# A change to a kernel

A Trainium2 kernel in raw Bass. Each change is traced through the code before it is run; then its result is given, and at the end why.

## The inputs

From the reference program:

~~~python
D_MODEL = 1024
BATCH = 1
SEQ = 256
DEPTH = 2
CTX_LEN = 256
GRID_W = 64
Q_BLOCK = 128
ROPE_THETA = 10000.0
EPS = 1e-6
F_GROUPS = 4
F_GROUP_DIM = 128
F_WIDTH = F_GROUPS * F_GROUP_DIM
MLA_HEADS = 8
MLA_Q_RANK = 256
MLA_KV_RANK = 256
MLA_NOPE_DIM = 64
MLA_ROPE_DIM = 32
MLA_QK_DIM = MLA_NOPE_DIM + MLA_ROPE_DIM
MLA_V_DIM = 64
MLA_WIDTH = MLA_HEADS * MLA_V_DIM
GQA_HEADS = 8
GQA_KV_HEADS = 2
GQA_GROUP = GQA_HEADS // GQA_KV_HEADS
GQA_HEAD_DIM = 64
GQA_WIDTH = GQA_HEADS * GQA_HEAD_DIM
GQA_KV_WIDTH = GQA_KV_HEADS * GQA_HEAD_DIM
N_BRANCHES = 3
D_FF = 4 * D_MODEL
N_MOD = 6
KV_COLS = MLA_KV_RANK + MLA_ROPE_DIM + 2 * GQA_KV_WIDTH
KV_SPLITS = (MLA_KV_RANK, MLA_KV_RANK + MLA_ROPE_DIM, MLA_KV_RANK + MLA_ROPE_DIM + GQA_KV_WIDTH)
REST_SPLITS = (F_WIDTH, F_WIDTH + MLA_Q_RANK, F_WIDTH + MLA_Q_RANK + GQA_WIDTH)
IN_COLS = KV_COLS + F_WIDTH + MLA_Q_RANK + GQA_WIDTH + N_BRANCHES * D_MODEL
D_FF_2 = 2816
NSA_HEADS = 8
NSA_GROUPS = 2
NSA_DH = 64
def setup_inputs(seed=0):
    out = dict(first_inputs(seed))
    for name, value in second_inputs(seed + 1).items():
        if name != "x":
            out[name + "_2"] = value
    return out
def setup_inputs(seed=0):
    import zlib
    import numpy as np
    out = dict(_drawn_inputs(seed))
    spreads = {}
    factors = {'ctx': 6.179,
     'b_ada': 4.541,
     'b_gate': 8.0,
     'mla_q_g': 8.0,
     'mla_kv_g': 8.0,
     'w_uq': 5.197,
     'w_uk': 5.846,
     'gqa_q_g': 8.0,
     'gqa_k_g': 8.0,
     'cmp_pos_k_2': 4.296,
     'gla_a_b_2': 2.969}
    for name, (base, spread) in spreads.items():
        noise = np.random.default_rng([zlib.crc32(name.encode()), seed]).standard_normal(out[name].shape)
        drawn = base * np.exp(spread * noise) if base else spread * noise
        out[name] = __import__('jax').numpy.asarray(drawn.astype(out[name].dtype))
    for name, factor in factors.items():
        out[name] = (out[name] * factor).astype(out[name].dtype)
    return out
~~~

## The kernel

This version passes the check below. Parts that the changes do not touch are left out, as marked.

~~~python
from contextlib import ExitStack, contextmanager
import concourse.bass as bass
from concourse import mybir
F32 = mybir.dt.float32
F32R = mybir.dt.float32r
ALU = mybir.AluOpType
ACT = mybir.ActivationFunctionType
AX = mybir.AxisListType.X
P = 128
D = 1024
KD = D // P
CTX, SEQ = 256, 256
TOK = CTX + SEQ
# ... lines 14 to 89 left out
    cols = np.tile(np.arange(grid_w), SEQ // grid_w).astype(np.float32)
# ... lines 91 to 131 left out
class Tally:
# ... lines 133 to 144 left out
    def next(self, name, n=1):
        self.count[name] = self.count.get(name, 0) + n
        return self.value(name)
    def take(self):
        b = self.bank
        self.bank = (b + 1) % BANKS
        return b, self.next(f"bank{b}")
    def again(self, b):
        return b, self.next(f"bank{b}")
    def last(self):
        b = (self.bank - 1) % BANKS
        return b, self.value(f"bank{b}")
# ... lines 157 to 173 left out
    def loop(self, reg, times, per):
# ... lines 175 to 181 left out
        before = dict(self.count)
# ... lines 183 to 185 left out
        added = {n: v - before.get(n, 0) for n, v in self.count.items() if v != before.get(n, 0)}
        assert added == per, {n: (added.get(n, 0), per.get(n, 0)) for n in {*added, *per}
                              if added.get(n, 0) != per.get(n, 0)}
        for n, v in per.items():
            self.count[n] = before.get(n, 0) + v * times
class Chip:
    def __init__(self, nc, ctx):
# ... lines 193 to 215 left out
        def kv_blocks(t, j):
            return t[:, at + j * blocks:at + (j + 1) * blocks].rearrange("p (j n) -> p j n", j=JP)
        self.kbuf = [kv_blocks(hbuf, x) for x in range(2)]
        self.kbuf_split = [(kv_blocks(hbuf_r, 2 + x), kv_blocks(hbuf_r, x)) for x in range(2)]
        self.const = sb("const", NCONST)
        self.vecT = sb("vecT", len(VEC_TILES) * P)
        self.mods = sb("mods", LAYERS * 2 * MODS)[:, :].rearrange("p (m s) -> p m s", s=2)
        self.silu_c = sb("silu_c", 2 * KD + 30)
        self.arena, self.arena_r = both("arena", ARENA)
        self.cmp_bias = sb("cmp_bias", 2 * HEADS * NCMP)[:, :].rearrange("p (q h n) -> p q h n", q=2, h=HEADS)
        hid_v, p_cmp = sb("hid_v", 2 * 2 * P), sb("p_cmp", 2 * HEADS * 32)
        self.hid_v = hid_v[:, :].rearrange("p (m g r n) -> p m g r n", m=2, g=2, r=4)
        self.p_cmp = p_cmp[:, :].rearrange("p (q h n) -> p q h n", q=2, h=HEADS)
        self.bias_row = self.arena[0:HEADS, BIAS_ROW:BIAS_ROW + 512]
        self.mod_rows = [hid_v[:, :], p_cmp[:, :]]
        self.stat = sb("stat", 64)
        self.rstd = sb("rstd", 40)
        self.ps = ctx.enter_context(nc.psum_tensor("ps", [P, BANKS, 512], F32))
        self.panel_landed = [sem(f"panel_landed{s}") for s in range(SLOTS)]
        self.hi_ready = [sem(f"hi_ready{s}") for s in range(SLOTS)]
        self.lo_ready = [sem(f"lo_ready{s}") for s in range(SLOTS)]
        self.panel_begun = sem("panel_begun")
        self.bank_done = [sem(f"bank_done{b}") for b in range(BANKS)]
        self.bank_read = [sem(f"bank_read{b}") for b in range(BANKS)]
        self.sem = {name: sem(name) for name in (
            "act_step", "dve_step",
            "const_in", "vec_in", "tok_in", "table_in", "neg_row", "silu_zero", "silu_plain", "row_out",
# ... lines 243 to 249 stand in the diff
            "oa_split", "rb_ready", "gate0_ready", "ob_squared", "ob_ready", "ob_rounded", "ob_split", "merged_plain",
            "merged_rounded", "merged")}
    def area(self, at, *dims, rounded=False):
        n = 1
        for d in dims:
            n *= d
        v = (self.arena_r if rounded else self.arena)[:, at:at + n]
        if len(dims) == 1:
            return v
        names = "abcd"[:len(dims)]
        return v.rearrange(f"p ({' '.join(names)}) -> p {' '.join(names)}", **dict(zip(names[1:], dims[1:])))
    def split(self, hi, lo, *dims):
        return self.area(hi, *dims, rounded=True), self.area(lo, *dims, rounded=True)
    def moved(self, result):
        return self.bank_read[result[0]], result[1]
    def col(self, name):
        at, n = CONST[name]
        return self.const[:, at:at + n]
    def vec(self, name, j):
        t, r, _ = VEC[name]
        return self.vecT[:, bass.ds(t * P + r + j, 1)]
class NormScratch:
    def __init__(self, base, nt):
        self.strips = base[:, 0:TOK]
        self.coef = base[:, TOK:TOK + 8 * nt].rearrange("p (t c) -> p t c", t=nt)
        self.tmp = [base[:, TOK + 32 + 4 * j:TOK + 32 + 4 * j + nt] for j in range(8)]
        self.mean_of = [base[:, TOK + 64 + j:TOK + 65 + j] for j in range(6)]
        self.means = base[:, TOK + 64:TOK + 70]
        self.ends = base[:, TOK + 72:TOK + 72 + 33 * nt].rearrange("p (t c) -> p t c", t=nt)
        self.gains = base[:, TOK + 204:TOK + 280]
def cut(v, *at):
    return v[0][at], v[1][at]
ALL = slice(None)
ARENA = 19456
CKV_HI, CKV_LO, CQ_HI, CQ_LO, VG, KG, QG, DFT1, KR, QR, QN, KN, FIN, OM, VM = (
    0, 1024, 2048, 3072, 4096, 4608, 5120, 7168, 7680, 8192, 9216, 11264, 13312, 15360, 17408)
PROB, PROBT, DIAG, ROT, OG = 0, 2048, 3072, 0, VM
SQ_CKV, SQ_CQ, SQ_QG, SQ_KG, STD_KV, STD_KG = OM, OM + 1024, VM, FIN + 1536, FIN + 512, FIN + 1024
FIN_HI, OM_HI, OG_HI, MIXED, TMP_M, GATES = DFT1, 0, 2048, QN, VG, FIN
MIXED_HI = 0
SQ, MEAN, STD, PLAIN = 0, 4096, 4608, 5120
HID, HID_HI, HID_SLOTS = 0, 4 * KD * TOK, 4
A2, A2_HI, SILU2, PLAIN2, SQ2, STD2 = 0, 5632, 11264, 12288, 16400, 18448
HQ_HI, HQ_LO = 1024, 3072
(QA, KSLC, KWIN, VSLC, VWIN, GA, KCMP, VCMP, HIDK, ALR, PCT, OA, PROB2, PROBT2, QB, KB, KIN, Z, T1, VB,
 RB, OB, DCH) = (0, 1024, 1280, 1536, 1792, 2048, 2112, 2128, 2256, 2320, 2576, 3088, 4112, 5648,
                 7184, 8208, 9232, 10256, 11280, 12304, 14352, 16400, 18704)
STATE, SQO, TAIL = PROB2, KB, OB
CAUSAL = DCH + 16
GATE1, OA_HI, OB_HI, MIXED2, MIXED2_HI = QA, GA, STATE + 1024, VB, RB
ENDS, SCRATCH_Y, NORM_SCRATCH = QN, 12288, 1024
XN, VN, TABLE, HOT, HOTC, BIAS_ROW = 0, 4096, 9216, 9344, 9856, VM
BIAS_TAKE = 14
SH1, SC1, G1, SH2, SC2, G2 = (KD * j for j in range(6))
HALVES = [(0, CTX), (CTX, TOK)]
N_VEC = len(VEC) + 2
PER_BANK = {f"bank{b}": 31 for b in range(BANKS)}
PER_LAYER = {**PER_BANK, "panel": PANELS_2, "squared": 3 * KD, "h_ready": 4 * KD, "act2_split": FT, "small_in": 48, "blocks_split": 2,
             "cmp_prob": 1, "nsa_prob": HEADS, "ob_squared": KD, "oa_split": 1, "ob_split": 2, "merged": 4}
def units(l):
    return [(kind, half, c, q) for kind in "mg" for half in ((0, 1) if l == 0 else (1,)) for c in range(HEADS // 2)
            for q in range(2)]
LAG = 2
GROUPS, LAST = ((1, 2, 4, 6, 8, 10, 11, 12, 19, 20, 22, 24, 26, 28), (1, 2, 4, 6, 11, 13)), (30, 14)
OPENED = (15, 16, 17, 18), (7, 8, 9, 10)
FOURIER = (32, 33), (16, 17)
ROUND = 16, 8
AHEAD = (13, 14, 15, 16, 28, 30, 32, 33), (5, 7, 8, 9, 13, 15, 16, 17)
def dft_steps(l):
    todo = [(half, g) for half in ((0, 1) if l == 0 else (1,)) for g in range(4)]
# ... lines 320 to 322 left out
def build(nc, W, out, scratch, copies):
    with ExitStack() as ctx:
        k = Chip(nc, ctx)
        S, ps, area = k.sem, k.ps, k.area
# ... lines 327 to 329 left out
        vg, fin = area(VG, 4, P), area(FIN, 4, TOK)
        qg, qn, qr = area(QG, 4, TOK), area(QN, 4, TOK), area(QR, 2, TOK)
# ... lines 332 to 335 left out
        dft1 = area(DFT1, 2, 2 * P)
# ... lines 337 to 346 left out
        branch_split = [k.split(hi, lo, 4, TOK) for hi, lo in ((FIN_HI, FIN), (OM_HI, OM), (OG_HI, OG))]
        mixed, mixed_split = area(MIXED, KD, TOK), k.split(MIXED_HI, MIXED, KD, TOK)
# ... lines 349 to 384 left out
        def gate(m):
            return area(GATES + m * TOK, TOK)
# ... lines 387 to 392 left out
        def _(sp):
# ... lines 394 to 516 left out
            def ffn(l, f):
                lay = bass.ds(l, 1)
                gate, up, down = (rows(W[f"{f}_w_{x}_2"][lay]) for x in ("gate", "up", "down"))
                def pair(c0, i=0, step=0):
                    for w in (up, gate):
                        s = slot()
                        load(s, [(at(s, 0, KD, 256), w[:, :, bass.ds(i * step + c0, 256)])])
# ... lines 524 to 592 left out
        def _(pe):
# ... lines 594 to 677 left out
            def first_norm(added):
                b = bank()
                for kt in range(KD):
                    pe.wait_ge(*k.moved(added[kt]))
# ... lines 682 to 787 left out
            def project(l, cols, behind=None):
                n = cols.stop - cols.start
                h, every = k.h, slice(0, TOK)
                if behind:
                    bs, part, scale = behind
# ... lines 793 to 859 left out
            def attention(l, cols):
# ... lines 861 to 869 left out
                for u in range(len(todo) + LAG):
# ... lines 871 to 921 left out
                    if u in FOURIER[l]:
                        w = view(panel(), 0, 4, 512)
                        if u == min(FOURIER[l]):
                            pe.wait_ge(S["branch_split"], T.next("branch_split", 4))
                        for m in (0, 2):
                            two_results(n, [tile(w, m + j, branch_split[0], cols) for j in range(2)])
# ... lines 928 to 942 left out
            def branches(l, cols):
                n = cols.stop - cols.start
                for c in range(2):
                    for g in range(1, 3):
                        for j in range(2):
                            w = view(panel(), 0, KD, 256)
                            two_results(n, [tile(w, m, k.h, cols) for m in range(2)])
                        w = view(panel(), 0, 4, 512)
                        if c == 0:
                            pe.wait_ge(S["branch_split"], T.next("branch_split"))
                        for m in (0, 2):
                            two_results(n, [tile(w, m + j, branch_split[g], cols) for j in range(2)])
            def mix_out(cols):
                n = cols.stop - cols.start
                scratch = norm_scratch(cols, False)
                done = []
                for j in range(3):
                    w = view(panel(), 0, KD, 256)
                    bs = [bank() for _ in range(2)]
                    for kt in range(KD):
                        if j == 0 and kt % 2 == 0:
                            pe.wait_ge(S["mixed_split"], T.next("mixed_split"))
                        mms = abreast([ps[:, b, 0:n] for b in bs],
                                      [tile(w, m, mixed_split, cols)[kt:kt + 1] for m in range(2)], kt == 0, kt == KD - 1)
                    for b, mm in zip(bs, mms):
                        mm.then_inc(k.bank_done[b], 1)
                        done.append((b, T.value(f"bank{b}")))
                    if j == 1:
                        shift(done[0:2], cols)
                        mean = T.last()
                        gain_sums(scratch.gains)
                b = bank()
                sums = T.last()
                weighted(b, range(4), cols, scratch.gains, mean)
                w = view(panel(), 0, KD, 256)
                for m in range(2):
                    result(n, tile(w, m, mixed_split, cols))
                    weighted(b, (4 + 2 * m, 5 + 2 * m), cols, scratch.gains, mean)
                return coefficients(cols, sums, scratch, 4)
            def mlp(l, cols, behind):
# ... lines 983 to 987 left out
                bs, part, scale = behind
# ... lines 989 to 994 left out
                for kt in range(4 * KD - HID_SLOTS):
                    if kt % 2 == 0:
                        w = view(panel(), 0, 2, D)
                    pe.wait_ge(S["hid_split"], T.next("hid_split"))
# ... lines 999 to 1010 left out
                for m in range(KD):
                    for j in range(2):
# ... lines 1013 to 1018 left out
                        for i in range(2):
                            kt = 4 * KD - HID_SLOTS + 2 * j + i
                            if m == 0:
                                pe.wait_ge(S["hid_split"], T.next("hid_split"))
# ... lines 1023 to 1063 left out
            behind = None
            for l in range(LAYERS):
# ... lines 1066 to 1069 left out
                ckv, cq = project(l, cols, behind)
                sums(cols)
                rope(heads(cols, ckv, cq))
                attention(l, cols)
                branches(l, cols)
                behind = mlp(l, cols, mix_out(cols))
            for kt in range(3, KD):
                behind[1](kt)
# ... lines 1078 to 1349 left out
        def _(pool):
            T = Tally()
            def low():
                s, _, _ = T.panel()
                pool.wait_ge(k.hi_ready[s], T.split_rounds(s))
                for c0 in range(0, SLOT, SLOT // 4):
                    part = slice(c0, c0 + SLOT // 4)
                    ins = pool.tensor_tensor(k.ring_lo[s][:, part], k.ring[s][:, part], k.ring_hi[s][:, part], ALU.subtract)
# ... lines 1358 to 1369 left out
        def _(act):
            T = Tally()
            def skip(n):
                for _ in range(n):
                    T.take()
                return T.last()
# ... lines 1376 to 1470 left out
            def project(l, cols, behind=None):
                n = cols.stop - cols.start
                if behind:
                    tiles, (scale, _) = behind
# ... lines 1475 to 1485 left out
                if not behind:
# ... lines 1487 to 1543 left out
            def attention(l, cols):
# ... lines 1545 to 1554 left out
                for u in range(len(todo) + LAG):
# ... lines 1556 to 1596 left out
                    if u in OPENED[l]:
                        for m in (gates, gates + 1):
                            b, v = T.take()
                            act.wait_ge(k.bank_done[b], v)
                            act.activation(mixed[:, m, cols], ps[:, b, 0:n_cols], ACT.Sigmoid,
# ... lines 1602 to 1604 left out
                        act.wait_ge(*k.moved(mixed_in))
                    if 0 <= u - ROUND[l] < 4:
                        g = u - ROUND[l]
                        act.activation(branch_split[0][0][:, g, cols], fin[:, g, cols], ACT.Copy) \
                            .then_inc(S["branch_rounded"], 1)
                    if u in FOURIER[l]:
                        skip(4)
                    if u in AHEAD[l] and u not in OPENED[l]:
                        split()
                    if pv_opens(u, todo):
                        attended = skip(1)
                return attended
            def branches(l, cols, attended):
                n = cols.stop - cols.start
                act.wait_ge(*k.moved(attended))
                for x, x_split in zip(branch[1:], branch_split[1:]):
                    act.activation(x_split[0][:, :, cols], x[:, :, cols], ACT.Copy).then_inc(S["branch_rounded"], 1)
                for c in range(2):
                    for g in range(1, 3):
                        for j in range(3):
                            split()
                            if j == 2:
                                continue
                            for m in (2 * j, 2 * j + 1):
                                used = (T.bank + 4) % BANKS
                                act.wait_ge(k.bank_read[used], T.value(f"bank{used}"))
                                b, v = T.take()
                                act.wait_ge(k.bank_done[b], v)
# ... lines 1633 to 1648 stand in the diff
                skip(4)
                mean = T.take()
                skip(3)
                sums = T.take()
                skip(2)
                squares(range(4), cols, mean)
                split()
                squares((4, 5), cols, mean)
                split()
                squares((6, 7), cols, mean)
                return coefficients(cols, sums, norm_scratch(cols, False), 4)
            def mlp(l, cols, behind):
                hid, _, hid_hi = hidden(l)
                tiles, (scale, _) = behind
                T.again(scale)
                def rectified(j, b, v):
                    act.wait_ge(k.bank_done[b], v)
                    act.activation(relu(l, j), ps[:, b, 0:TOK if l == 0 else SEQ], ACT.Relu).then_inc(S["relu_ready"], 1)
                def up(panels=range(4)):
                    for j in panels:
                        split()
                        for m in range(2):
                            used = (T.bank + BANKS - HID_SLOTS) % BANKS
                            act.wait_ge(k.bank_read[used], T.value(f"bank{used}"))
                            rectified(2 * j + m, *T.take())
                for j in range(4):
                    if j == 2:
                        split()
# ... lines 1677 to 1683 left out
                def rounded(kt):
                    act.activation(hid_hi[:, kt % HID_SLOTS, :], hid[:, kt, :], ACT.Copy).then_inc(S["hid_rounded"], 1)
# ... lines 1686 to 1691 left out
                    act.wait_ge(k.bank_read[used], T.value(f"bank{used}"))
                    rounded(kt)
                for m in range(2):
                    rectified(4 * KD - 2 + m, *T.take())
                split()
                for kt in range(2, 4 * KD):
                    if kt >= HID_SLOTS:
                        act.wait_ge(S["hid_used"], T.next("hid_used"))
                    else:
                        used = (T.bank + BANKS - HID_SLOTS + kt) % BANKS
                        act.wait_ge(k.bank_read[used], T.value(f"bank{used}"))
                    rounded(kt)
                    if kt % 2 == 1:
                        split()
                root_table()
                skip(KD)
                mean = T.take()
                sums = T.take()
                if l == 0:
                    skip(1)
                squares(range(KD), cols, mean)
                return coefficients(cols, sums, norm_scratch(cols, l == 1), 4 if l == 0 else 0)
            behind = None
            for l in range(LAYERS):
                cols = slice(0 if l == 0 else CTX, TOK)
                halves, mod = (0, 1) if l == 0 else (1,), l * MODS
                if l == 0:
                    first_norm(plain, modulated(SC1, SH1, (0, 1)))
# ... lines 1720 to 1727 stand in the diff
                    modulate_tokens(plain, cols, modulated(MODS + SC1, MODS + SH1, halves), behind[1])
            def rounded(gain, hi, ready="h_rounded", tiles=None):
                for kt in range(KD):
                    if ready == "y_ready":
                        if kt == KD - 1:
                            act.wait_ge(*k.moved(behind[1]))
                        else:
                            act.wait_ge(S["y_ready"], T.next("y_ready"))
                    elif tiles is None:
                        b = (T.bank + kt) % BANKS
                        act.wait_ge(k.bank_read[b], T.value(f"bank{b}"))
                    else:
                        if kt % 2 == 0:
                            split()
                        act.wait_ge(*k.moved(tiles[kt]))
                    act.activation(hi[:, kt, :], y[:, kt, :], ACT.Identity, scale=gain(kt)).then_inc(S["final_ready" if ready == "final_ready" else "h_rounded"], 1)
                    act.activation(area(SQ2, KD, SEQ)[:, kt, :], y[:, kt, :], ACT.Square).then_inc(S["squared"], 1)
            def gained(name, l):
                return lambda kt: k.vec(name, l * KD + kt)
            def deviation():
                b, v = T.take()
                act.wait_ge(k.bank_done[b], v)
                act.activation(rstd2, ps[:, b, 0:SEQ], ACT.Sqrt, scale=1.0 / D, bias=eps).then_inc(k.bank_read[b], 1)
            def ffn(panels_after):
                def pair(j, two, first=False):
                    split()
                    skip(2)
                    if first:
# ... lines 1756 to 1762 left out
                    act.activation(act2_split[0][:, two, :], act2[:, two, :], ACT.Copy).then_inc(S["act2_rounded"], 1)
# ... lines 1764 to 1771 left out
            def in_projections():
# ... lines 1773 to 1783 left out
                two = lambda b: ps[:, b, 0:2 * P].rearrange("p (t c) -> p t c", t=2)
# ... lines 1785 to 1793 left out
                for key, value in ((kslc, vslc), (kwin, vwin)):
# ... lines 1795 to 1800 left out
                    act.activation(value, two(b), ACT.Copy).then_inc(k.bank_read[b], 1)
# ... lines 1802 to 1925 left out
            def merge(l):
# ... lines 1927 to 1934 left out
                for j in range(4):
                    split()
                    skip(2)
                    two = slice(2 * j, 2 * j + 2)
                    act.wait_ge(S["merged_plain"], T.next("merged_plain"))
                    act.activation(mixed2_split[0][:, two, :], gate1[:, two, :], ACT.Copy).then_inc(S["merged_rounded"], 1)
# ... lines 1941 to 1962 left out
        def _(dve):
            T = Tally()
            def skip(n):
                for _ in range(n):
                    T.take()
                return T.last()
# ... lines 1969 to 1982 left out
            def modulation(group, b, v):
# ... lines 1984 to 1987 left out
                dve.tensor_tensor(k.mods[:, four, :], ps[:, b, 0:8].rearrange("p (m s) -> p m s", s=2),
                                  over(bias.unsqueeze(2), [P, 4, 2]), ALU.add).then_inc(k.bank_read[b], 1)
                dve.wait_ge(*k.moved((b, v)))
            def scales(rows, step="dve_step"):
                for sc in rows:
                    ins = dve.tensor_scalar(k.mods[:, sc:sc + KD, :], k.mods[:, sc:sc + KD, :], 1.0, None, ALU.add)
                ins.then_inc(S[step], 1)
                dve.wait_ge(S[step], T.next(step))
# ... lines 1996 to 2016 left out
            def first_norm(dst):
# ... lines 2018 to 2023 left out
                for kt in range(KD):
                    dve.tensor_tensor(dst[:, kt, :], k.xT[:, kt, :], mean, ALU.subtract).then_inc(S["centred"], 1)
# ... lines 2026 to 2038 left out
            def low_half(kt, cols):
                dve.wait_ge(S["h_rounded"], T.next("h_rounded"))
                dve.tensor_tensor(k.h[1][:, kt, cols], plain[:, kt, cols], k.h[0][:, kt, cols],
                                  ALU.subtract).then_inc(S["h_ready"], 1)
# ... lines 2043 to 2056 left out
            def gain_means(scratch, b, v):
                means, mean_of = scratch.means, scratch.mean_of
                dve.wait_ge(k.bank_done[b], v)
                dve.tensor_reduce(means, ps[:, b, 0:6 * KD].rearrange("p (k c) -> p c k", c=6), AX, ALU.add) \
                    .then_inc(k.bank_read[b], 1)
                dve.wait_ge(*k.moved((b, v)))
                dve.tensor_scalar(means, means, 1.0 / D, None, ALU.mult).then_inc(S["dve_step"], 1)
# ... lines 2064 to 2066 left out
                dve.scalar_tensor_tensor(mean_of[4], mean_of[5], mean_of[5], mean_of[4], ALU.mult, ALU.subtract) \
                    .then_inc(S["dve_step"], 1)
                dve.wait_ge(S["dve_step"], T.next("dve_step"))
                dve.tensor_scalar(mean_of[4], mean_of[4], -1.0, EPS, ALU.mult, ALU.add).then_inc(S["dve_step"], 1)
                dve.wait_ge(S["dve_step"], T.next("dve_step"))
            def shifted(m, b, v, cols, residual_of, tiles):
# ... lines 2073 to 2075 left out
                ins = dve.scalar_tensor_tensor(x, ps[:, b, 0:cols.stop - cols.start], -1.0 / (tiles * P), x, ALU.mult, ALU.add)
                ins.then_inc(S["shifted"], 1)
                return ins
            def coefficients(cols, scratch, tiles):
# ... lines 2080 to 2091 left out
                if tiles:
                    dve.tensor_tensor(outer, minus_m, minus_m, ALU.mult)
                    dve.scalar_tensor_tensor(gm, minus_m, mean_of[1], coef[:, :, 3], ALU.mult, ALU.add)
                    dve.scalar_tensor_tensor(gb, minus_m, mean_of[3], coef[:, :, 5], ALU.mult, ALU.add)
                    dve.scalar_tensor_tensor(q, minus_m, mean_of[2], coef[:, :, 4], ALU.mult, ALU.add) \
                        .then_inc(S["dve_step"], 1)
                    dve.wait_ge(S["dve_step"], T.next("dve_step"))
                    dve.tensor_tensor(var, coef[:, :, 6], outer, ALU.subtract).then_inc(S["var_ready"], 1)
                    dve.tensor_tensor(q, q, minus_m, ALU.mult)
                    dve.tensor_tensor(tmp[5], gm, gm, ALU.mult)
                    dve.scalar_tensor_tensor(gb, gm, mean_of[0], gb, ALU.mult, ALU.add).then_inc(S["dve_step"], 1)
                    dve.wait_ge(S["dve_step"], T.next("dve_step"))
                    dve.tensor_tensor(q, q, coef[:, :, 7], ALU.add).then_inc(S["dve_step"], 1)
                    dve.wait_ge(S["dve_step"], T.next("dve_step"))
                    dve.tensor_tensor(q, q, tmp[5], ALU.subtract).then_inc(S["dve_step"], 1)
                    dve.wait_ge(S["dve_step"], T.next("dve_step"))
                    dve.wait_ge(S["std_ready"], T.next("std_ready"))
                    dve.scalar_tensor_tensor(coef[:, :, 2], std, mean_of[5], gm, ALU.mult, ALU.add).then_inc(S["rows_ready"], 1)
                    dve.scalar_tensor_tensor(tmp[6], std, mean_of[4], gb, ALU.mult, ALU.add).then_inc(S["dve_step"], 1)
                    dve.wait_ge(S["dve_step"], T.next("dve_step"))
                    dve.tensor_tensor(tmp[6], tmp[6], std, ALU.mult).then_inc(S["dve_step"], 1)
                    dve.wait_ge(S["dve_step"], T.next("dve_step"))
                    dve.tensor_tensor(outer, tmp[6], q, ALU.add).then_inc(S["var_ready"], 1)
# ... lines 2115 to 2119 left out
                else:
                    dve.tensor_tensor(outer, minus_m, minus_m, ALU.mult).then_inc(S["dve_step"], 1)
                    dve.wait_ge(S["dve_step"], T.next("dve_step"))
                    dve.tensor_tensor(var, coef[:, :, 6], outer, ALU.subtract).then_inc(S["var_ready"], 1)
# ... lines 2124 to 2127 left out
            def applied(name, l, cols, parts, scale, out, ready, low):
                n = cols.stop - cols.start
                done = []
                for i in range(KD + 2):
                    if i < KD:
# ... lines 2133 to 2135 left out
                        dve.scalar_tensor_tensor(x, x, k.vec(f"{name}_g", l * KD + i), ps[:, b, 0:n], ALU.mult, ALU.add) \
# ... lines 2137 to 2157 left out
            def project(l, cols, behind=None):
                if behind:
                    tiles, _, (scale, _) = behind
# ... lines 2161 to 2163 left out
                def latent(j, x_split, name, cs, tile=None):
                    b, v = tile or T.take()
                    dve.wait_ge(S["latent_rounded"], T.next("latent_rounded"))
                    dve.scalar_tensor_tensor(x_split[1][:, j, cs], ps[:, b, 0:cs.stop - cs.start], k.vec(name, 2 * l + j),
                                             x_split[0][:, j, cs], ALU.mult, ALU.subtract).then_inc(k.bank_read[b], 1)
                for j in range(2):
                    latent(j, ckv_split, "mla_kv_g", slice(0, TOK), tiles[j])
                if behind:
# ... lines 2172 to 2191 left out
            def rope():
# ... lines 2193 to 2202 left out
                for j, (name, x) in enumerate(todo):
                    ins = dve.tensor_tensor(x[:, CTX:TOK], x[:, CTX:TOK], area(ROT + j * SEQ, SEQ), ALU.add)
                ins.then_inc(S["roped"], 1)
            def attention(l, cols):
# ... lines 2207 to 2211 left out
                def moved(u):
                    kind, half, c, q = todo[u]
                    b, n = out_of
                    dve.wait_ge(k.bank_done[b], n)
                    o = om if kind == "m" else og
                    dve.tensor_copy(o[:, c, slice(*HALVES[half])], ps[:, b, 0:SEQ]).then_inc(k.bank_read[b], 1)
# ... lines 2218 to 2239 left out
                for u in range(len(todo) + LAG):
# ... lines 2241 to 2261 left out
                        dve.tensor_copy(dft1, ps[:, b, :].rearrange("p (t c) -> p t c", t=2)).then_inc(k.bank_read[b], 1)
                        second = True
                    if u in OPENED[l]:
                        opened += [T.take() for _ in range(2)]
                    if 0 <= u - ROUND[l] < 4:
                        hi, lo = branch_split[0]
                        g = u - ROUND[l]
                        dve.wait_ge(S["branch_rounded"], T.next("branch_rounded"))
                        dve.tensor_tensor(lo[:, g, cols], fin[:, g, cols], hi[:, g, cols], ALU.subtract) \
                            .then_inc(S["branch_split"], 1)
                    if u in FOURIER[l]:
                        for m in range(4):
                            m += 4 * (u == FOURIER[l][1])
                            dve.wait_ge(*k.moved(opened[m]))
                            b, v = T.take()
                            dve.wait_ge(k.bank_done[b], v)
                            dve.tensor_tensor(mixed[:, m, cols], mixed[:, m, cols], ps[:, b, 0:n_cols], ALU.mult) \
                                .then_inc(k.bank_read[b], 1)
                    if pv_opens(u, todo):
                        out_of = T.take()
                moved(len(todo) - 1)
                scales((l * MODS + SC2,) + ((MODS + SC1,) if l == 0 else ()))
            def branches(l, cols):
                n = cols.stop - cols.start
                if l == 0:
                    x = k.xT[:, :, cols]
                    dve.tensor_scalar(x, x, ALPHA, None, ALU.mult)
                for part, x_split in zip(branch[1:], branch_split[1:]):
# ... lines 2290 to 2319 stand in the diff
                    x = k.xT[:, tile, c0:c1]
                    ins = dve.scalar_tensor_tensor(x, ps[:, b, c0 - cols.start:c1 - cols.start],
                                                   k.mods[:, g + tile, s:s + 1], x, ALU.mult, ALU.add)
                return ins
            behind = None
            for l in range(LAYERS):
                cols = slice(0 if l == 0 else CTX, TOK)
                n = cols.stop - cols.start
                halves = (0, 1) if l == 0 else (1,)
                mod = l * MODS
                if l == 0:
                    first_norm(plain)
                project(l, cols, behind)
                sums(l)
                heads()
                rope()
                attention(l, cols)
                branches(l, cols)
                scratch = norm_scratch(cols, False)
                tiles = [T.take() for _ in range(4)]
                mean, gains = T.take(), T.take()
                tiles += [T.take() for _ in range(2)]
                skip(1)
                tiles += [T.take() for _ in range(2)]
                def added(m, g):
                    b, v = tiles[m]
                    dve.wait_ge(k.bank_done[b], v)
                    residual(m, b, cols, halves, g).then_inc(k.bank_read[b], 1)
                for m in range(2):
                    added(m, mod + G1)
                gain_powers("ln1", l, scratch)
                for m in range(2, 4):
                    added(m, mod + G1)
# ... lines 2353 to 2355 left out
                for m in range(4, 6):
                    added(m, mod + G1)
                for m in range(4, 6):
                    shifted(m, *mean, cols, tiles, 2)
                for m in range(6, KD):
                    added(m, mod + G1)
                    if m == KD - 1:
                        dve.wait_ge(*k.moved(tiles[m]))
                        x = k.xT[:, m, cols]
                        dve.scalar_tensor_tensor(x, ps[:, mean[0], 0:n], -1.0 / (2 * P), x, ALU.mult, ALU.add) \
# ... lines 2366 to 2372 left out
                def squared(j, o, tile=None):
                    b, v = tile or T.take()
                    dve.wait_ge(S["relu_ready"], T.next("relu_ready"))
# ... lines 2376 to 2381 left out
                with dve.Fori(0, 2) as i, T.loop(i, 2, {"tiles": 8, "relu_ready": 8}):
                    for j in range(8):
                        squared(j, hid[:, bass.ds(i * 8 + (8 + j), 1), :].rearrange("p o n -> p (o n)"))
                def low(kt):
                    dve.wait_ge(S["hid_rounded"], T.next("hid_rounded"))
                    dve.tensor_tensor(hid_lo[:, kt, :], hid[:, kt, :], hid_hi[:, kt % HID_SLOTS, :], ALU.subtract) \
                        .then_inc(S["hid_split"], 1)
# ... lines 2389 to 2403 left out
                for m in range(KD + 1):
                    if m < KD:
                        added(m, mod + G2)
# ... lines 2407 to 2413 left out
                dve.scalar_tensor_tensor(x, ps[:, mean[0], 0:n], -1.0 / P, x, ALU.mult, ALU.add) \
                    .then_inc(k.bank_read[mean[0]], 1)
                behind = coefficients(cols, scratch, 4 if l == 0 else 0)
                _, parts, scale = behind
                if l == 0:
                    applied("ln2", l, cols, parts, scale, plain, "scaled", lambda kt: low_half(kt, cols))
                else:
                    def first_remainder(kt):
                        dve.wait_ge(S["h_rounded"], T.next("h_rounded"))
                        dve.scalar_tensor_tensor(k.h2[1][:, kt, :], y[:, kt, :], k.vec("ffn1_norm_2", kt), k.h2[0][:, kt, :],
                                                 ALU.mult, ALU.subtract).then_inc(S["h_ready"], 1)
# ... lines 2425 to 2434 left out
            def remainders(kts, gain, x_split):
                for kt in kts:
                    dve.wait_ge(S["h_rounded"], T.next("h_rounded"))
                    dve.scalar_tensor_tensor(x_split[1][:, kt, :], y[:, kt, :], gain(kt), x_split[0][:, kt, :],
                                             ALU.mult, ALU.subtract).then_inc(S["h_ready"], 1)
            def residuals(scale, gain, x_split):
                for m in range(KD):
                    b, v = T.take()
                    dve.wait_ge(k.bank_done[b], v)
                    dve.scalar_tensor_tensor(y[:, m, :], ps[:, b, 0:SEQ], scale, y[:, m, :], ALU.mult, ALU.add) \
# ... lines 2445 to 2453 left out
            def parts(x, hi, lo):
                dve.tensor_scalar(hi, x, 1.0, None, ALU.mult).then_inc(S["dve_step"], 1)
                dve.wait_ge(S["dve_step"], T.next("dve_step"))
                return dve.tensor_tensor(lo, x, hi, ALU.subtract)
            def ffn(gain, x_split):
                def pair(j, two, first=False):
# ... lines 2460 to 2462 left out
                    x, s = act2[:, two, :], area(SILU2, 2, 2, SEQ)[:, j % 2]
# ... lines 2464 to 2470 left out
                    dve.tensor_tensor(act2_split[1][:, two, :], x, act2_split[0][:, two, :], ALU.subtract) \
# ... lines 2472 to 2477 left out
            def in_projections(l):
# ... lines 2479 to 2482 left out
                for kt in range(KD + 2):
# ... lines 2484 to 2486 left out
                    if kt >= 2:
                        dve.wait_ge(S["h_rounded"], T.next("h_rounded"))
                        dve.tensor_tensor(k.h2[1][:, kt - 2, :], plain2[:, kt - 2, :], k.h2[0][:, kt - 2, :], ALU.subtract) \
# ... lines 2490 to 2494 left out
                for x, name in enumerate(("cmp_pos_k_2", "cmp_pos_v_2")):
                    t, r, _ = VEC[name]
                    for g in range(2):
                        b, v = T.take()
                        dve.wait_ge(k.bank_done[b], v)
                        for half in range(2):
                            at = slice(HD * half, HD * half + HD)
                            src = ps[at, b, 0:SEQ].rearrange("p (n j e) -> p e j n", j=JP // 2, e=2)
                            for s in range(2):
                                pos = k.vecT[at, bass.ds(l * JP + (t * P + r + s * JP // 2), JP // 2)]
                                ins = dve.tensor_tensor(
                                    k.kbuf[x][at, s * JP // 2:(s + 1) * JP // 2, g * NCMP:(g + 1) * NCMP], src[:, half, :, s:s + NCMP],
                                    over(pos.unsqueeze(2), [HD, JP // 2, NCMP]), ALU.add)
# ... lines 2508 to 2511 left out
                for h in range(GH):
                    b, v = T.take()
                    dve.wait_ge(k.bank_done[b], v)
                    dve.tensor_scalar(z[:, h, :], ps[:, b, 0:SEQ], k.vec("gla_a_b_2", l * GH + h), None,
                                      ALU.add) \
# ... lines 2517 to 2520 left out
                dve.scalar_tensor_tensor(z, z, 0.0, t1, ALU.min, ALU.subtract).then_inc(S["dve_step"], 1)
                dve.wait_ge(S["dve_step"], T.next("dve_step"))
                flat = lambda v: v.rearrange("p h t -> p (h t)")
                dve.tensor_tensor_scan(flat(t1), chain, flat(z), 0.0, ALU.mult, ALU.add) \
# ... lines 2525 to 2527 left out
                dve.tensor_tensor(chunks(tail), over(chunks(t1)[:, :, CHUNK - 1:CHUNK], [P, GH * NCH, CHUNK]),
                                  chunks(t1), ALU.subtract).then_inc(S["decay_ready"], 1)
# ... lines 2530 to 2554 left out
            def sparse_attention():
                pc = k.p_cmp[:, :, :, 0:NCMP]
                for a in range(2):
                    b, v = T.take()
                    dve.wait_ge(k.bank_done[b], v)
                    dve.tensor_tensor(pc[:, :, 4 * a:4 * a + 4, :],
                                      ps[:, b, 0:8 * NCMP].rearrange("p (q c n) -> p q c n", q=2, c=4),
                                      k.cmp_bias[:, :, 4 * a:4 * a + 4, :], ALU.add) \
# ... lines 2563 to 2566 left out
                dve.tensor_reduce(st, pc, AX, ALU.max).then_inc(S["dve_step"], 1)
                dve.wait_ge(S["dve_step"], T.next("dve_step"))
                dve.tensor_tensor(pc, pc, over(st.unsqueeze(3), wide), ALU.subtract).then_inc(S["cmp_max"], 1)
                heads3 = ga.rearrange("p q (h b) -> p q h b", b=3)
                def compressed():
                    dve.wait_ge(S["cmp_exp"], T.next("cmp_exp"))
                    dve.tensor_reduce(st, pc, AX, ALU.add).then_inc(S["dve_step"], 1)
# ... lines 2574 to 2576 left out
                    dve.tensor_tensor(st, st, heads3[:, :, :, 0], ALU.mult).then_inc(S["dve_step"], 1)
# ... lines 2578 to 2583 left out
                def moved(u):
                    b, n = out_of[u // 2]
                    dve.wait_ge(k.bank_done[b], n)
                    return dve.tensor_copy(oa[:, u // 2, :], ps[:, b, 0:SEQ]).then_inc(k.bank_read[b], 1)
                def scores(u):
                    c, q = u // 2, u % 2
                    n = (q + 1) * P
                    for a in range(2):
                        b, v = T.take()
                        dve.wait_ge(k.bank_done[b], v)
                        dve.tensor_tensor(prob2[q][:, a], ps[:, b, 0:2 * n].rearrange("p (j t) -> p j t", j=2),
                                          over(k.bias[:, c + 4 * a, 2 * P - n:2 * P].unsqueeze(1), [P, 2, n]),
                                          ALU.add) \
# ... lines 2597 to 2600 left out
                def probabilities(u):
# ... lines 2602 to 2606 left out
                    two = sums.rearrange("p (a j) -> p a j", a=2)
                    dve.tensor_tensor(two, two, heads3[:, q, c:c + 5:4, 1:3], ALU.mult).then_inc(S["dve_step"], 1)
# ... lines 2609 to 2631 left out
            def linear_attention(l):
# ... lines 2633 to 2640 left out
                for n in range(NCH - 1):
                    for hp in range(2):
                        b, v = T.take()
                        dve.wait_ge(k.bank_done[b], v)
                        two = state[:, n, 2 * hp:2 * hp + 2, :]
                        kv = ps[:, b, :].rearrange("p (h c) -> p h c", h=2)
                        if n == 0:
                            ins = dve.tensor_copy(two, kv)
                        else:
                            for j in range(2):
                                h = 2 * hp + j
                                ins = dve.scalar_tensor_tensor(two[:, j, :], state[:, n - 1, h, :], dch[:, h, n:n + 1],
                                                               kv[:, j, :], ALU.mult, ALU.add)
# ... lines 2654 to 2657 left out
                dve.tensor_tensor(oa_split[1], oa, oa_split[0], ALU.subtract).then_inc(S["oa_split"], 1)
# ... lines 2659 to 2665 left out
            def merge(l):
# ... lines 2667 to 2670 left out
                for hp in range(2):
                    two, four = slice(2 * hp, 2 * hp + 2), slice(4 * hp, 4 * hp + 4)
                    dve.wait_ge(*k.moved(stds[hp]))
                    dve.reciprocal(t1[:, two, :], t1[:, two, :]).then_inc(S["dve_step"], 1)
                    dve.wait_ge(S["dve_step"], T.next("dve_step"))
                    heads = ob[:, four, :].rearrange("p (h v) t -> p h v t", v=2)
                    dve.tensor_tensor(heads, heads, over(t1[:, two, :].unsqueeze(2), [P, 2, 2, SEQ]), ALU.mult) \
# ... lines 2678 to 2684 left out
                    dve.tensor_tensor(ob_split[1][:, four, :], ob[:, four, :], ob_split[0][:, four, :], ALU.subtract) \
                        .then_inc(S["ob_split"], 1)
                skip(2)
                for j in range(4):
                    two = slice(2 * j, 2 * j + 2)
# ... lines 2690 to 2695 left out
                    dve.tensor_tensor(gate1[:, two, :], gate1[:, two, :], gate0[:, two, :], ALU.add) \
                        .then_inc(S["merged_plain"], 1)
                    dve.wait_ge(S["merged_rounded"], T.next("merged_rounded"))
                    dve.tensor_tensor(mixed2_split[1][:, two, :], gate1[:, two, :], mixed2_split[0][:, two, :],
                                      ALU.subtract).then_inc(S["merged"], 1)
# ... lines 2701 to 2723 left out
def kernel(**inputs):
# ... lines 2725 to 2731 left out
    for name, a in arrays.items():
        feed[f"in_{name}"] = a
        W[name] = nc.dram_tensor(f"in_{name}", a.shape, mybir.dt.from_np(a.dtype), kind="ExternalInput").ap()
    out = nc.dram_tensor("out", (1, SEQ, D), F32, kind="ExternalOutput").ap()
    scratch = nc.dram_tensor("bias_by_distance", (HEADS, 512), F32, kind="Internal").ap()
# ... lines 2737 to 2740 left out
~~~

## The check

Each version is built for the chip and then run in the instruction-level simulator with its race detector on. The run must end, and the outputs must be finite and agree with the reference within bounds. A version can fail by a data race, a semaphore race, a deadlock, NaN or inf, wrong values, a read of memory that it has not written, or a refusal by the build. The simulator fills memory that was never written with NaN and refuses most reads of bytes that still belong to an earlier tile.

## Change 1, to the kernel above

~~~diff
--- before.py
+++ after.py
@@ -243,7 +243,7 @@
             "row_copied", "bias_in", "final_ready", "first_rows", "last_rows", "out_done",
             "y_ready", "feature_rows_in", "gains_ready", "shifted", "var_ready", "std_ready", "rows_ready", "centred", "squared", "scaled", "h_plain", "h_rounded", "h_ready",
             "mods_ready", "squared_qk", "normed", "latent_rounded", "rstd_ready", "roped", "row_max", "prob_ready",
-            "branch_rounded", "branch_split", "gated", "mixed_rounded", "mixed_split", "relu_ready", "hid_rounded", "hid_split",
+            "branch_rounded", "branch_split", "mixed_rounded", "mixed_split", "relu_ready", "hid_rounded", "hid_split",
             "hid_used",
             "silu_ready", "act2_plain", "act2_rounded", "act2_split", "blocks_split", "small_in", "minus_abs_z", "log1p_ready", "decay_ready", "edecay",
             "cmp_max", "cmp_exp", "cmp_prob", "nsa_max", "nsa_exp", "nsa_prob", "oa_rounded",
@@ -1633,16 +1633,18 @@
                                 act.activation(gate(m)[:, cols], ps[:, b, 0:n], ACT.Sigmoid,
                                                bias=k.vec("b_gate", (l * 3 + g) * KD + 4 * c + m)).then_inc(k.bank_read[b], 1)
                         if (c, g) == (1, 2):
-                            mixed_half(0, cols)
-                        skip(4)
-            def mixed_half(c, cols):
-                act.wait_ge(S["gated"], T.next("gated", 4))
+                            mixed_half(0, cols, summed)
+                        summed = [T.take() for _ in range(4)]
+                return summed
+            def mixed_half(c, cols, summed):
                 for j in range(2 * c, 2 * c + 2):
+                    for tile in summed[2 * (j % 2):2 * (j % 2) + 2]:
+                        act.wait_ge(*k.moved(tile))
                     two = slice(2 * j, 2 * j + 2)
                     act.activation(mixed_split[0][:, two, cols], mixed[:, two, cols], ACT.Copy) \
                         .then_inc(S["mixed_rounded"], 1)
-            def mix_out(l, cols):
-                mixed_half(1, cols)
+            def mix_out(l, cols, summed):
+                mixed_half(1, cols, summed)
                 split()
                 split()
                 root_table()
@@ -1720,8 +1722,8 @@
                 project(l, cols, behind)
                 sums(cols)
                 heads(cols)
-                branches(l, cols, attention(l, cols))
-                behind = mix_out(l, cols)
+                summed = branches(l, cols, attention(l, cols))
+                behind = mix_out(l, cols, summed)
                 modulate_tokens(plain, cols, modulated(mod + SC2, mod + SH2, halves), behind[1])
                 behind = mlp(l, cols, behind)
                 if l == 0:
@@ -2290,30 +2292,33 @@
                     dve.wait_ge(S["branch_rounded"], T.next("branch_rounded"))
                     dve.tensor_tensor(x_split[1][:, :, cols], part[:, :, cols], x_split[0][:, :, cols], ALU.subtract) \
                         .then_inc(S["branch_split"], 1)
-                tm = area(TMP_M, TOK)[:, cols]
+                added = {}
                 for c in range(2):
                     for g in range(1, 3):
                         skip(4)
                         if (c, g) == (1, 2):
                             mixed_low(0, cols)
+                            mixed_low(1, cols)
                         for t in range(4):
                             m = mixed[:, 4 * c + t, cols]
                             b, v = T.take()
                             dve.wait_ge(k.bank_done[b], v)
                             dve.wait_ge(*k.moved(((b + 4) % BANKS, T.value(f"bank{(b + 4) % BANKS}"))))
-                            dve.tensor_tensor(tm, gate(t)[:, cols], ps[:, b, 0:n], ALU.mult) \
-                                .then_inc(k.bank_read[b], 1)
-                            dve.wait_ge(*k.moved(T.last()))
-                            step = "dve_step" if g == 1 else "gated"
-                            dve.tensor_tensor(m, m, tm, ALU.add).then_inc(S[step], 1)
-                            dve.wait_ge(S[step], T.next(step))
-                mixed_low(1, cols)
-            def mixed_low(c, cols):
-                for j in range(2 * c, 2 * c + 2):
-                    two = slice(2 * j, 2 * j + 2)
-                    dve.wait_ge(S["mixed_rounded"], T.next("mixed_rounded"))
-                    dve.tensor_tensor(mixed_split[1][:, two, cols], mixed[:, two, cols], mixed_split[0][:, two, cols],
-                                      ALU.subtract).then_inc(S["mixed_split"], 1)
+                            dve.tensor_tensor(ps[:, b, 0:n], gate(t)[:, cols], ps[:, b, 0:n], ALU.mult) \
+                                .then_inc(S["dve_step"], 1)
+                            if g == 2:
+                                dve.wait_ge(*k.moved(added[4 * c + t]))
+                            dve.wait_ge(S["dve_step"], T.next("dve_step"))
+                            dve.tensor_tensor(m, m, ps[:, b, 0:n], ALU.add).then_inc(k.bank_read[b], 1)
+                            added[4 * c + t] = b, v
+                            if (c, g, t) == (1, 2, 2):
+                                mixed_low(2, cols)
+                mixed_low(3, cols)
+            def mixed_low(j, cols):
+                two = slice(2 * j, 2 * j + 2)
+                dve.wait_ge(S["mixed_rounded"], T.next("mixed_rounded"))
+                dve.tensor_tensor(mixed_split[1][:, two, cols], mixed[:, two, cols], mixed_split[0][:, two, cols],
+                                  ALU.subtract).then_inc(S["mixed_split"], 1)
             def residual(tile, b, cols, halves, g):
                 for s in halves:
                     c0, c1 = HALVES[s]
~~~

### Trace

1. The diff, hunk by hunk.
 - Semaphore list: "gated" is removed.
 - ACT `branches`: `skip(4)` becomes `summed = [T.take() for _ in range(4)]`, returned at the end. `mixed_half(0, cols, summed)` is called before the reassignment at (1, 2).
 - ACT `mixed_half`: one `gated` wait of 4 becomes two `bank_read` waits before each `j`.
 - ACT `mix_out` and the layer loop pass `summed` through.
 - DVE `branches`: `tm` (TMP_M in SBUF) is dropped. The product is written in place to `ps[:, b, 0:n]` with `dve_step`, and the add reads it and increments `bank_read[b]`. `added` records (b, v). `mixed_low` now takes one `j`, and the calls move to 0 and 1 at (1, 2), 2 after t = 2 of (1, 2), and 3 at the end.

2. Bank counts. Each (c, g) on PE opens 4 gate banks (two panels, two results each) and 4 sum banks, 8 in all. ACT takes 4 gates (j = 0, 1; m = 2j, 2j+1), then 4 for `summed`. DVE does `skip(4)`, then four takes. Every queue moves 8 banks per (c, g), as before, and each sum bank still gets one `bank_done` and one `bank_read`. PER_BANK stays at 31. With BANKS = 8 the gates sit at a base B to B+3 and sums at B+4 to B+7, the same banks in every (c, g).

3. Do the `dve_step` counts still match? Before, g == 1 gave one `dve_step` per t and g == 2 one `gated`. Now every t gives one `dve_step`, with one `T.next("dve_step")` behind it. PER_LAYER's printed names have neither, and `T.loop` counts concern loops elsewhere; this code is unrolled Python. The increment and the wait are on the same engine and paired, so values agree.

4. Operand legality. `dve.tensor_tensor(ps[:, b, 0:n], gate(t)[:, cols], ps[:, b, 0:n], ALU.mult)` has one PSUM input and one SBUF input, with fp32 output to PSUM at a 4-byte dtype. n is 512 in layer 0, one 2 KiB bank. The Trainium skill's PSUM page permits VectorE PSUM writes of 4-byte dtypes and at most one tensor input from PSUM. The second add has `m` in SBUF and one PSUM input. Both are legal. Input and output coincide exactly, and with a PSUM operand the 2-port mode is unavailable, so elements are read before they are written.

5. Does the product reach the add? Product increments `dve_step`; `dve.wait_ge(S["dve_step"], T.next("dve_step"))` stands before the add. Closed for the PSUM read after write. The bank's `bank_read` now comes from the add, so PE may reopen the bank only after the add completed.

6. Gate reads against ACT's next gate writes. In (0, 2), ACT writes `gate(m)` for m = 0..3 after waiting `used = (T.bank + 4) % BANKS`, the sum bank of the earlier (0, 1) with the same t. The value is `T.value(f"bank{used}")` on ACT. At ACT's m = 0, T.bank = B, used = B+4, whose latest take was `summed[0]` of the preceding group. Its `bank_read` now means the add finished, which stands after the product that reads `gate(t)`. The product is complete because the add waited on it. The order is kept.

7. First trip on DVE, (0, 1), t = 0: waits `bank_done[b]`, then the gate bank's `bank_read`, (b+4)%8, which is ACT's gate activation finished. The product follows. The add then reads and writes `mixed[:, 0, cols]`. Who wrote it last? The Fourier multiply in attention: `dve.tensor_tensor(mixed..., ps..., ALU.mult).then_inc(k.bank_read[b], 1)`. Is there a wait between? Formerly the g == 1 path had no explicit wait on it either; its waits before the add were `bank_done[b]`, the gate bank's `bank_read` and the product's own count. In layer 0 the Fourier multiplies come at u = 32 and 33, and later `scales` waits a `dve_step` and the remainders wait `branch_rounded`. The Fourier banks are reopened by PE after their `bank_read`: 8 banks per (c, g) pass over all, so a `bank_done` of a bank implies PE waited for its reader. By t = 0 only banks up to B+5 are sure to have been reopened. The gate waits cover B; this path has the same ordering before the add as before, with the product's completion wait retained by `dve_step`.

8. g == 2: the add of (c, 1) on `m` must be complete. `added[4 * c + t]` holds (b, v) from g = 1, and `dve.wait_ge(*k.moved(added[4 * c + t]))` waits on that add's `bank_read`. At that time the bank's reader count in g = 2 has not advanced past v on this same b, since the g = 2 add increments later. For t = 0, c = 0: wait v; the g = 2 add makes v+1. Could `bank_read[b]` be met by another increment? Each take has one, in order. Closed.

9. ACT `mixed_half(0, cols, summed)` at (1, 2): `summed` then holds (1, 1)'s tiles, not (0, 2)'s. The wait on (1, 1)'s bank B+4+t at its value covers the (1, 1) add for t, and bank counts are ordered: the (0, 2) add on the same bank gave one less. Is that sufficient for mixed tile t of c = 0? The (0, 2, t) add wrote `mixed[:, t]`, incremented the bank, and PE reopened it only later, so the later value includes it. For j = 0, tiles 0 and 1; j = 1, tiles 2 and 3. They match two = 0..1 and 2..3. Race tracking: an increment of the same semaphore reached the higher value only with the lower one, so the order holds.

10. Could this deadlock? ACT at (1, 2), after its gates, waits (1, 1)'s adds; DVE's (1, 1) adds need only PE and (1, 1) gates. ACT's gate waits for `used` already demand the same values: m = 0..3 at (1, 2) wait B+4..B+7 from (1, 1). So these waits are already met. DVE then enters (1, 2) `mixed_low(0)`, `mixed_low(1)`, needing two `mixed_rounded`, which ACT supplies after the gates of (1, 2). ACT's third `split()` at j == 2 precedes it and depends on panels, as before.

11. `mixed_low(2, cols)` stands after t = 2's add of (1, 2). It waits the third `mixed_rounded`. ACT, in `mixed_half(1, cols, summed)`, waits `summed[0]` and `summed[1]` of (1, 2): adds t = 0 and t = 1, both already issued. It rounds j = 2 (tiles 4, 5). DVE continues to t = 3 and `mixed_low(3)`; ACT waits `summed[2]`, `summed[3]`, available after t = 3. No cycle. PE's (1, 2) sums do not wait on `mixed_split`, which is first awaited in `mix_out`. PE needs four `mixed_split` at kt = 0, 2, 4, 6; DVE gives j = 0, 1, 2, 3 in order.

12. Where do the rounded bytes go? MIXED_HI = 0, 8 × 512 = 4096 words, covering 0 to 4095. This region includes OM_HI = 0 to 2047 and OG_HI = 2048 to 4095, the `branch_split` highs that PE reads in `branches`. Tile pair j writes words 1024j to 1024j+1023. g = 1 reads OM_HI, g = 2 reads OG_HI. j = 0, 1 at (1, 2) overwrite OM_HI, last read by PE in (1, 1); the wait on (1, 1)'s sums implies those matmuls done for all four tiles only if every bank is waited. j = 0 waits sums 0 and 1 only, but writes 0 to 1023, which is OM_HI tiles 0 and 1, read by all four (1, 1) sums. The ACT gate loop at (1, 2) has already waited all four `used` banks B+4..B+7 of (1, 1), so sums 2 and 3 are done.

13. The same for j = 2: writes words 2048 to 3071, OG_HI tiles 0 and 1. The (1, 2) sums 2 and 3 on PE read every `branch_split[2]` tile, OG_HI included, as the contraction of 4 tiles. ACT's j = 2 waits only `summed[0:2]`, adds t = 0 and t = 1 of (1, 2). Does anything tie that to PE's sums m = 2, 3? `for m in (0, 2): two_results(...)` issues sums 2 and 3 after sums 0 and 1. The add of t = 1 needs only `bank_done` of sum 1. Formerly `gated` 4 for c = 1 implied all four sums done. ACT between has only `mixed_half` in `mix_out`, with no earlier wait on those banks. So ACT may write OG_HI while PE streams it for sums 2 and 3.

14. Can another engine close it? DVE's `mixed_low` order is downstream of ACT. PE waits nothing from ACT there except panel and bank state. `branch[2]` low halves are OG = VM, not MIXED. `branch_split` uses `k.split(hi, lo)` on OG_HI = 2048 with 4 × 512 words, and MIXED_HI with KD × 512 from 0, both in `arena_r`. The overlap is exact and unordered in both layers; in layer 1 the same tiles use columns 256 to 511. DVE's j = 2 low write goes to MIXED = QN in place and is harmless here.

15. Weighing. Counts, operands and cycles hold, and `gate` reuse is ordered. The fault is the write of `mixed_split[0][:, 4:6, cols]` against PE's still unfinished reads of `branch_split[2][0]` tiles 0 and 1: no wait orders them on any schedule, and the detector looks for exactly that. A data race is forecast, ahead of any wrong values it might cause.

Verdict before the run: it fails with a data race (chance of passing: 9 in 100).

### Result

The version failed with a data race.

~~~text
RaceCondition: Single-core race (core 0)
WRITE(arena_r) without proper synchronization with prior op READ(arena_r) which is PE instruction #2384, but this WRITE is only synchronized with PE instructions through #2378.
Prior Instruction I-4063 :  PE Matmult out=[dt.float32@ps_set:[[4096, 128], [1, 512]]] in=[dt.float32r@arena_r_set+2048:[[19456, 128], [1, 512]], dt.float32r@ring3_r_set+384:[[2048, 128], [1, 128]]] start_tensor_calc=False stop_tensor_calc=False tile_size=(128, 128) tile_position=(0, 0) 
Current Instruction I-15168 : ACT Activation wait:S[bank_read6]>=37 out=[dt.float32r@arena_r_set+2048:[[19456, 128], [1, 1024]]] in=[dt.float32@arena_set+11264:[[19456, 128], [1, 1024]], 0, 1, 0] func=ActivationFunctionType.Copy  update:S[mixed_rounded]++1
~~~

## Trying a fix

Step 13 found it: the ACT copy at `arena_r` +2048, past `bank_read6>=37`, meets PE #2384, sum 3's read of `OG_HI` into bank 0. A repair owes ACT `bank_done` of sums 2 and 3; their `bank_read` would deadlock, since `mixed_low(2, cols)` precedes add 3.

~~~diff
--- before.py
+++ after.py
@@ -1645,4 +1645,6 @@
                         .then_inc(S["mixed_rounded"], 1)
             def mix_out(l, cols, summed):
+                for b, v in summed[2:]:
+                    act.wait_ge(k.bank_done[b], v)
                 mixed_half(1, cols, summed)
                 split()
~~~

Both waits are met only when the last matmuls of sums 2 and 3 have completed, so every read of `OG_HI` precedes the copy for j = 2. PE needs nothing from `mixed_low` for them, so no cycle arises, and no count changes. The remaining risk is a second fault hidden behind the first, in the in-place PSUM products or in left-out lines; it seems small. Chance of passing: 88 in 100.

The patched version passed the check.

The run confirms that waiting for sums 2 and 3 removes the race and adds no deadlock; the patched version was not run on a chip. It cures the fault, and gives up the overlap of the copy with those sums. A little of that overlap was safe, since the copy for `j = 2` replaces only tiles 0 and 1 of `OG_HI`. That `two_results` increments `bank_done` with a sum's last matmul stands in left-out lines; the printed `mix_out` does it so, and the passing run agrees with it. The wait on sum 2 is redundant. "their `bank_read` would deadlock" holds for sum 3 alone: add 2 precedes `mixed_low(2, cols)`. The waits could also stand in `mixed_half`, before `j = 2`.

## Why change 1 failed

A write needs order after every read of the bytes that it replaces, not only after the results that it consumes. Before the change `T.next("gated", 4)` gave that order: four adds, each after its sum's `bank_done`. The Trainium skill's TensorE page says matmuls complete in program order, so the fourth sum's `bank_done` covers all four.

A chip can be harmed: the overview page calls unsynchronised concurrent access a real hazard, and PE could multiply merged values instead of the branch's. Whether the timing hits is not run.

The trace in hindsight. The forecast was right, and step 13 decided it.

One phrase there is false: "no earlier wait on those banks". The gates of (1, 2) wait on `bank_read` of those four banks, as step 12 says, but at the (1, 1) values, one lower, so the fault stands. Step 12's "only if every bank is waited" is too strict: matmuls complete in program order, so a wait that covers the last sum covers all four.

Step 7 leans partly on the old ordering being kept rather than on a full chain. `BANKS` = 8 in step 2 is assumed from an unprinted line, but the message bears it out: a row of `ps` is 4096 words, eight times 512. The patched version keeps the in-place PSUM product, the `added` waits and the new `mixed_low` order, which settles the doubt of step 7 for the simulator only. No second fault showed.

To carry over. When one wait for a whole group of results is split into waits per tile, list every buffer that the waiting write overwrites and check that each of its readers, including matmuls issued after the tiles now waited for, is still covered.
